# A change to a kernel

A Trainium2 kernel in raw Bass. Each change is traced through the code before it is run; then its result is given, and at the end why.

## The inputs

From the reference program:

~~~python
D_MODEL = 1024
BATCH = 1
SEQ = 512
DEPTH = 2
DEC_BATCH = 8
DEC_SEQ = 4
PAST_LEN = 1024
PAGE_SIZE = 128
N_MIXERS = 2
N_NSA = (DEPTH + 1) // 2
N_ML = DEPTH // 2
NSA_HEADS = 16
NSA_KV_HEADS = 4
NSA_HPG = NSA_HEADS // NSA_KV_HEADS
HEAD_DIM = D_MODEL // NSA_HEADS
CMP_LEN = 32
CMP_STRIDE = 16
CMP_HID = HEAD_DIM
SEL_BLK = 64
SEL_TOPK = 16
WINDOW = 512
Q_BLK = 128
FORCE_BONUS = 1e4
NSA_Q_W = NSA_HEADS * HEAD_DIM
NSA_KV_W = NSA_KV_HEADS * HEAD_DIM
NSA_IN = NSA_Q_W + 6 * NSA_KV_W + 3 * NSA_HEADS
ML_HEADS = 8
ML_DQK = D_MODEL // (2 * ML_HEADS)
ML_DV = D_MODEL // ML_HEADS
ML_CHUNK = 64
ML_QK_W = ML_HEADS * ML_DQK
ML_V_W = ML_HEADS * ML_DV
ML_IN = 2 * ML_QK_W + 2 * ML_V_W + 2 * ML_HEADS
D_FF = 4 * D_MODEL
CONV_W = 3
RMS_EPS = 1e-6
MASK_NEG = -1e30
kernel_name = "nsa_mlstm_hybrid_decode_step"
~~~

The reference program's inputs, by name, type and shape:

~~~text
x_prompt: float32 [1, 512, 1024]
x_sample: float32 [8, 4, 1024]
cache_nsa_kv: float32 [1, 80, 128, 4, 4, 64]
cache_nsa_win: float32 [1, 8, 512, 2, 4, 64]
state_mlstm_C: float32 [1, 8, 8, 128, 64]
state_mlstm_n: float32 [1, 8, 8, 64]
state_mlstm_m: float32 [1, 8, 8]
state_ffn_conv: float32 [2, 8, 2, 8192]
page_table: int32 [8, 8]
norm_g: float32 [2, 4, 1024]
w_nsa_in: float32 [1, 1024, 2608]
w_nsa_out: float32 [1, 1024, 1024]
w_cmp1: float32 [1, 2, 32, 64, 64]
w_cmp2: float32 [1, 2, 64, 64]
cmp_pos: float32 [1, 32, 2, 64]
w_ml_in: float32 [1, 1024, 3088]
b_ml_gate: float32 [1, 2, 8]
ml_head_norm: float32 [1, 1024]
w_ml_out: float32 [1, 1024, 1024]
w_ffn_up: float32 [2, 1024, 8192]
ffn_conv_w: float32 [2, 3, 8192]
ffn_conv_b: float32 [2, 8192]
w_ffn_down: float32 [2, 4096, 1024]
~~~

## The kernel

This version passes the check below. Parts that the changes do not touch are left out, as marked.

~~~python
from contextlib import ExitStack
import concourse.bass as bass
import numpy as np
from concourse import mybir
F32 = mybir.dt.float32
I32 = mybir.dt.int32
ALU = mybir.AluOpType
ACT = mybir.ActivationFunctionType
AX = mybir.AxisListType.X
P = 128
D = 1024
KT = D // P
SEQ = 512
NB, NS = 8, 4
SMP = NB * NS
T = SEQ + SMP
HALF = T // 2
FF = 4096
# ... lines 19 to 32 left out
RING = 4
SLOT = KT * 256
def tables():
# ... lines 36 to 69 left out
    for name, a in t.items():
        at[name] = (c, a.shape[0], a.shape[1])
        out[:a.shape[0], c:c + a.shape[1]] = a
        c += a.shape[1]
    return out, at
class Chain:
    def __init__(self, eng, sem, base=0):
        self.eng, self.sem, self.base, self.k = eng, sem, base, 0
    def link(self, ins):
        self.k += 1
        ins.then_inc(self.sem, 1)
        self.eng.wait_ge(self.sem, self.base + self.k)
M_Q = 0
# ... lines 83 to 102 stand in the diff
        return M_Q + 2 * (k + 1)
    if k < W_AO:
# ... lines 105 to 112 stand in the diff
        return M_MV + 5 * ((k - W_ML - 4) // 2 + 1)
    if k < W_MO:
        return M_MOG + 2 * (k - W_ML - 8 + 1)
    return M_MO + 2 * (k - W_MO + 1)
def loaded(k):
    return 16 * (k // RING + Q_LOADS + (AO_LOADS - 1 if k >= W_AO else 0))
def trunk(nc, A, O, at, n_const):
    ctx = ExitStack()
    with ctx:
        def sb(name, width, dt=F32, rows=P):
            return ctx.enter_context(nc.sbuf_tensor(name, [rows, width], dt))
        def sem(name):
# ... lines 125 to 131 stand in the diff
        R = ring[:, :].rearrange("p (s k c) -> p s k c", s=RING, k=KT)
        NG = sb("NG", 64)
        CW = sb("CW", 384)
        CB = sb("CB", 128)
        HN = sb("HN", 8)
        POS = sb("POS", 32)
        WG = sb("WG", KT * 64)[:, :].rearrange("p (k c) -> p k c", k=KT)
        ones = sb("ones", P)
        eps = sb("eps", 1)
        turn = sb("turn", 2)
        RT = sb("RT", T)
        RR = sb("RR", T)
        PT_I = sb("PT_I", PAGES * NB, I32, 1)
        ARENA = 30900
        arena = sb("arena", ARENA)
# ... lines 147 to 151 left out
        def area(start):
            place = [start]
# ... lines 154 to 161 left out
        ZT = arena[:, ARENA - KT * T:ARENA].rearrange("p (k t) -> p k t", k=KT)
# ... lines 163 to 175 left out
        CT = a(3 * 512, "p (s g c j) -> p s g c j", s=3, g=4, c=2)
# ... lines 177 to 186 left out
        BC = a(248, "p (g i j) -> p g i j", g=2, i=4)
# ... lines 188 to 191 left out
        ST = a(4 * 4, "p (s c) -> p s c", s=4)
        b_ = area(ct_at)
        KS = b_(1024, "p (r t) -> p r t", r=2)
        VS = b_(1024, "p (r i c) -> p r i c", r=2, i=4)
# ... lines 196 to 199 left out
        RCW, RCB = x_(384, "p (i c) -> p i c", i=3), x_(128)
        f = area(0)
        YT = f(32 * T, "p (k t) -> p k t", k=32)
        U = f(4 * 562, "p (s c) -> p s c", s=4)
# ... lines 204 to 210 stand in the diff
        SEL = [ring[:, i * 4096:(i + 1) * 4096].rearrange("p (g c) -> p g c", g=PAGES) for i in range(2)]
        s_ = area(0)
        WB = [s_(2048, "p (i c) -> p i c", i=4) for _ in range(2)]
        KTW = s_(1024, "p (g t) -> p g t", g=2)
        SPT = s_(15 * ROWS, "p (j r) -> p j r", j=15)
        assert s_.place[0] <= 4 * KVW
        s_ = area(scratch_at)
        KTB = s_(2048, "p (g t) -> p g t", g=2)
        SS = SP_ = s_(1664)
        SOA = s_(2 * NB * ROWS, "p (g b r) -> p g b r", g=2, b=NB)
        QB = [s_(2 * ROWS, "p (g r) -> p g r", g=2) for _ in range(2)]
        SST, PCN, AT, NEWB, SE = s_(12), s_(64), s_(64), s_(32), s_(60)
        m_ = area(0)
        QM = m_(4 * T, "p (n t) -> p n t", n=4)
        KM = m_(4 * T, "p (n t) -> p n t", n=4)
# ... lines 226 to 234 left out
        TK = m_(120, "p (i q h) -> p i q h", i=5, q=3)
# ... lines 236 to 238 left out
        MP, DC, GB, DCT = m_(12, rows=MLH), m_(12, rows=MLH), m_(2, rows=MLH), m_(8, rows=MLH)
# ... lines 240 to 255 left out
        s_x, s_par, s_wg, s_w1, s_pt = sem("s_x"), sem("s_par"), sem("s_wg"), sem("s_w1l"), sem("s_pt")
        s_w = [sem(f"s_ring{i}") for i in range(RING)]
        s_cst, s_xp, s_xe = sem("s_cst"), sem("s_xp"), sem("s_xe")
        s_sq, s_ss, s_rt, s_nrm = sem("s_sq"), sem("s_ss"), sem("s_rt"), sem("s_nrm")
        s_dc, s_gth = sem("s_dc"), sem("s_gth")
        s_mm = sem("s_mm")
        s_qe, s_kve, s_ge, s_tk, s_tke = sem("s_qe"), sem("s_kve"), sem("s_ge"), sem("s_tk"), sem("s_tke")
# ... lines 263 to 269 stand in the diff
        s_rowe, s_tkm, s_tkv, s_ktm, s_kwv, s_rd = (
            sem(n) for n in ("s_rowe", "s_tkm", "s_tkv", "s_ktm", "s_kwv", "s_rd"))
        s_c0, s_c0t, s_c0e, s_n0t, s_qx, s_cth = (sem(n) for n in ("s_c0", "s_c0t", "s_c0e", "s_n0t", "s_qx", "s_cth"))
        s_ma, s_md1, s_mex, s_md2, s_min, s_mi1, s_mit, s_md3, s_md4 = (
            sem(n) for n in ("s_ma", "s_md1", "s_mex", "s_md2", "s_min", "s_mi1", "s_mit", "s_md3", "s_md4"))
        s_ms, s_mrt, s_hv, s_mt, s_mo = (sem(n) for n in ("s_ms", "s_mrt", "s_hv", "s_mt", "s_mo"))
        s_kb, s_cu, s_cn, s_nu, s_nn, s_cst2 = (sem(n) for n in ("s_kb", "s_cu", "s_cn", "s_nu", "s_nn", "s_cst2"))
        s_cp, s_cpe, s_mlo, s_cso = (sem(n) for n in ("s_cp", "s_cpe", "s_mlo", "s_cso"))
        s_kvp, s_cjz, s_cjp, s_cj = sem("s_kvp"), sem("s_cjz"), sem("s_cjp"), sem("s_cj")
        s_sl = [sem("s_sl0"), sem("s_sl1")]
        s_bp, s_bpe, s_ctp, s_cte, s_cm, s_t1, s_t2, s_gl, s_kc, s_kce = (
            sem(n) for n in ("s_bp", "s_bpe", "s_ctp", "s_cte", "s_cm", "s_t1", "s_t2", "s_gl", "s_kc", "s_kce"))
        s_stg, s_qk, s_tt, s_nm, s_ex, s_sc, s_tp, s_te, s_pv, s_ot, s_nc = (
            sem(n) for n in ("s_stg", "s_qk", "s_tt", "s_nm", "s_ex", "s_sc", "s_tp", "s_te", "s_pv", "s_ot", "s_nc"))
        s_qb, s_ktp, s_kte, s_sqk, s_snm, s_sex, s_pcn, s_at, s_ate, s_imp = (
# ... lines 285 to 291 stand in the diff
        NU = len(UNITS)
        CUTS, ACT_CUTS = (2, 3), (1, 6)
        KC0 = {0: 1600, 1: 0, 2: 1056}
        def unit_width(br, i):
            return NCMP_P if br == 0 else (i + 1) * P
        def turned(a_):
            for l2 in range(2):
                for g2 in range(2):
                    dst = CT[64 * l2:64 * l2 + 64, a_ % 3].rearrange("p g c j -> p g (c j)")[:, g2:4:2, :]
                    src = PS[64 * g2:64 * g2 + 64, a_ % 2, 256 * l2:256 * l2 + 256]
                    yield dst, src.rearrange("p (g x) -> p g x", g=2)
# ... lines 303 to 332 left out
        def nsa_pe(pe):
# ... lines 334 to 430 left out
            def sample(i2, bb, more):
# ... lines 432 to 446 left out
                for q in range(6):
                    if q >= 2:
                        pe.wait_ge(s_kte, b6 + (q - 1))
                    for j in range(4):
                        src = (SEL[bb][:, 4 * (q % 2) + j, (q // 2) * P:(q // 2 + 1) * P] if q < 4
# ... lines 452 to 534 left out
            def gelu(e1):
                act.wait_ge(s_t2, e1 + 1)
                for c in range(2):
                    last = nc.scalar.activation(GL[0:HD, c, :, 0:NCMP], T2[0:HD, c, :, 0:NCMP], ACT.Gelu_apprx_tanh,
                                                bias=BP[0:HD, c:c + 1])
                last.then_inc(s_gl, 1)
# ... lines 541 to 843 left out
            def chunk(bank, r, mc):
                for k in range(KT):
                    for hf in range(2):
                        last = mm(PS[:, bank + hf, 0:HALF], R[:, r, k, mc * P:(mc + 1) * P],
                                  HT[:, k, hf * HALF:(hf + 1) * HALF], start=(k == 0), stop=(k == KT - 1))
                return last
# ... lines 850 to 1001 left out
        def ml_act(act):
# ... lines 1003 to 1049 left out
            for u in range(16):
# ... lines 1051 to 1054 left out
                if c:
                    act.wait_ge(s_mt, c)
                    act.wait_ge(s_md4, u + 1)
                    for h2 in range(2):
                        last = nc.scalar.activation(NUM[:, (c + 1) % 2, 2 * n + h2, :],
                                                    PS[:, 2 + u % 2, h2 * W129:(h2 + 1) * W129], ACT.Copy,
                                                    scale=TK[:, c, 0, 2 * n + h2:2 * n + h2 + 1])
# ... lines 1062 to 1071 left out
        def ml_dve(dve, chain):
            v = nc.vector
            tt = v.tensor_tensor
# ... lines 1075 to 1102 left out
            for m in range(10):
                pr, i = divmod(m, 5)
# ... lines 1105 to 1156 left out
            def norm_heads(j):
# ... lines 1158 to 1164 left out
                for h in range(MLH):
                    last = v.tensor_tensor_reduce(out=SQH[0:rows, h, :], in0=num[:, h, 0:DV], in1=num[:, h, 0:DV],
                                                  scale=1.0, scalar=0.0, op0=ALU.mult, op1=ALU.add,
# ... lines 1168 to 1177 left out
            def gated(j):
                i = 4 if j == 0 else j - 1
                t0, rows = TILES[i]
                dve.wait_ge(s_mt, j + 1)
                for h in range(MLH):
                    v.scalar_tensor_tensor(out=OT[:, h, t0:t0 + rows],
                                           in0=PS[:, 6 + h // 4, (h % 4) * P:(h % 4) * P + rows],
                                           scalar=HN[:, h:h + 1], in1=OS[:, h, t0:t0 + rows],
                                           op0=ALU.mult, op1=ALU.mult).then_inc(s_mo, 1)
# ... lines 1187 to 1197 left out
            def add_intra(u):
# ... lines 1199 to 1204 left out
                ps = PS[:, 4 + u % 2, 0:2 * W129].rearrange("p (h v) -> p h v", h=2)
# ... lines 1206 to 1213 left out
            for u in range(16):
# ... lines 1215 to 1221 left out
                for h2 in range(2):
                    rows = slice(64 * h2, 64 * h2 + 64)
                    ps = PS[rows, 2 + u % 2, 260:260 + W129]
# ... lines 1225 to 1242 left out
        def ml_pool(pool):
# ... lines 1244 to 1271 left out
            with nc.allow_non_contiguous_dma(reason="512 sums change places"):
                for h2 in range(2):
                    pool.dma_start(O["mlstm_n_prompt"][0, 0].rearrange("(n h) d -> h d n", h=2)[h2],
                                   CS[64 * h2:64 * h2 + 64, :, h2, DV]).then_inc(s_mlo, 16)
            pool.wait_ge(s_cpe, 1)
            pool.dma_start(O["mlstm_C_prompt"][0, 0].rearrange("(n h) v d -> v n h d", h=2)
# ... lines 1278 to 1283 stand in the diff
        w_up = [A["w_ffn_up"][i].rearrange("(k p) c -> p k c", p=P) for i in range(DEPTH)]
        w_dn = [A["w_ffn_down"][i].rearrange("(g k p) c -> g p k c", p=P, k=KT) for i in range(DEPTH)]
        w_ml = A["w_ml_in"][0].rearrange("(k p) c -> p k c", p=P)
        w_mo = A["w_ml_out"][0].rearrange("(k p) c -> p k c", p=P)
        def halves(ap, n=T):
            return ap.rearrange("p (h c) -> p h c", h=2)
        @block.sync
        def _(sp):
            def slot(k, src):
                r = k % RING
                if k >= RING:
                    sp.wait_ge(s_mm, freed(k - RING))
# ... lines 1296 to 1326 left out
            for k in range(4):
                kk = W_AO + k
                sp.wait_ge(s_mm, freed(kk - RING))
                sp.wait_ge(s_spv, NB + 2)
                for gp in range(2):
                    for g2 in range(2):
                        sp.dma_start(R[64 * g2:64 * g2 + 64, kk % RING, 4 * gp:4 * gp + 4, :],
                                     w_out_rows[2 * gp + g2, :, :, k * 256:(k + 1) * 256].rearrange("h d c -> d h c"))\
                            .then_inc(s_w[kk % RING], 16)
# ... lines 1336 to 1353 stand in the diff
                slot(W_MO + k, w_mo[:, :, k * 256:(k + 1) * 256])
            ffn_loads(1)
        @block.tensor
        def _(pe):
            mm, tr = nc.tensor.matmul, nc.tensor.transpose
            def arrived(k):
                pe.wait_ge(s_w[k % RING], loaded(k))
            def setup():
                pe.wait_ge(s_x, 48)
                for g in range(10):
                    i, hf = divmod(g, 2)
# ... lines 1365 to 1399 left out
            def chunk(bank, lhs, src, normed=None):
                for k in range(KT):
                    if normed is not None:
                        pe.wait_ge(s_nrm, normed + k + 1)
                    for hf in range(2):
                        last = mm(PS[:, bank + hf, 0:HALF], lhs(k), src[:, k, hf * HALF:(hf + 1) * HALF],
                                  start=(k == 0), stop=(k == KT - 1))
                return last
# ... lines 1408 to 1454 left out
            def out_product(w0, m0, z0, ready):
                for s, n in ready:
                    pe.wait_ge(s, n)
                for m in range(8):
                    if m % 2 == 0:
                        arrived(w0 + m // 2)
                    if m >= 4:
                        pe.wait_ge(s_z, z0 + m - 3)
                    r = (w0 + m // 2) % RING
                    chunk(2 * (m % 4), lambda k: R[:, r, k, (m % 2) * P:(m % 2 + 1) * P], OT).then_inc(s_mm, 1)
            def ffn(l):
                pe.wait_ge(s_sil, 16 * (l + 1))
                for g in range(2):
                    for c in range(32):
                        cc = 32 * g + c
# ... lines 1470 to 1505 stand in the diff
                    for c in range(4):
                        last = tr(PS[0:18, 2 + g % 6, c * P:(c + 1) * P], UL[:, 4 * g + c, :], ident)
                    last.then_inc(s_sop, 1)
            def turn_back():
                pe.wait_ge(s_nrm, 60)
                pe.wait_ge(s_soe, 32)
                for g in range(10):
                    i, hf = divmod(g, 2)
                    if g == 1:
                        pe.wait_ge(s_nrm, 64)
# ... lines 1516 to 1541 left out
        def _(act):
            copy = nc.scalar.copy
# ... lines 1544 to 1551 left out
            def root(idx):
# ... lines 1553 to 1555 left out
                nc.scalar.activation(halves(RT[:, :]), PS[:, 0:2, 0:HALF], ACT.Sqrt, bias=eps[:, 0:1],
                                     scale=1.0 / D).then_inc(s_rt, 1)
            def project():
                for n in range(8):
# ... lines 1560 to 1562 left out
                    nc.scalar.activation(halves(QT[:, n, :]), PS[:, 2 * (n % 4):2 * (n % 4) + 2, 0:HALF], ACT.Copy,
                                         scale=HD ** -0.5).then_inc(s_qe, 1)
                for i, (t0, rows) in enumerate(TILES):
                    act.wait_ge(s_mm, M_GATE + i + 1)
                    nc.scalar.activation(G[0:rows, i, :], PS[0:rows, (15 + i) % 8, 0:48], ACT.Sigmoid).then_inc(s_ge, 1)
            def out_copies(m0):
                for m in range(8):
                    act.wait_ge(s_mm, m0 + m + 1)
                    copy(halves(ZT[:, m, :]), PS[:, 2 * (m % 4):2 * (m % 4) + 2, 0:HALF]).then_inc(s_z, 1)
            def ffn(l):
# ... lines 1573 to 1601 stand in the diff
                    copy(SO[:, g * 512:(g + 1) * 512], PS[0:18, 2 + g % 6, :]).then_inc(s_soe, 1)
            def turn_back():
                for g in range(10):
                    i, hf = divmod(g, 2)
                    rows = TILES[i][1]
                    act.wait_ge(s_fp, g + 1)
                    copy(YR[0:rows, i, hf * 512:(hf + 1) * 512], PS[0:rows, g % 8, :]).then_inc(s_fe, 1)
# ... lines 1609 to 1639 left out
        def _(dve):
            v = nc.vector
            chain = Chain(dve, s_dc)
            def setup():
                for g in range(10):
                    i, hf = divmod(g, 2)
# ... lines 1646 to 1656 left out
            def scaled(idx, src, dst, add):
# ... lines 1658 to 1671 left out
                done = [0]
# ... lines 1673 to 1686 left out
            def project():
                m = 0
                for pr in range(3):
                    for i, (t0, rows) in enumerate(TILES):
                        dve.wait_ge(s_mm, M_KV + m + 1)
                        dst = KVP[:, i, pr * 512:(pr + 1) * 512] if i < 4 else KVS[0:SMP, pr * 512:(pr + 1) * 512]
                        v.tensor_copy(dst, PS[0:rows, m % 8, :]).then_inc(s_kve, 1)
                        m += 1
                m = 20
                for q in range(4):
                    dve.wait_ge(s_tk, q + 1)
                    v.tensor_copy(KTS[:, q // 2, q % 2, 0:SEQ], PS[:, m % 8, :]).then_inc(s_tke, 1)
                    m += 1
# ... lines 1700 to 1745 stand in the diff
        def _(pool):
            g = nc.gpsimd
            g.memset(ones[:, :], 1.0)
            g.memset(eps[:, :], EPS).then_inc(s_cst, 1)
# ... lines 1750 to 1766 left out
            with nc.allow_non_contiguous_dma(reason="1536 gates change places"):
                for s in range(NS):
                    pool.dma_start(GS[HEADS * s:HEADS * (s + 1), :, :],
                                   gsc.rearrange("(b s) (h r) -> s h b r", s=NS, r=3)[s]).then_inc(s_gsi, 16)
# ... lines 1771 to 1799 stand in the diff
                pool.dma_start(so, SO[2:18, :]).then_inc(s_soo, 16)
            ffn(0)
            pool.wait_ge(s_soo, 32)
# ... lines 1803 to 1820 left out
def kernel(**inputs):
# ... lines 1822 to 1826 left out
    A = {name[3:]: nc.dram_tensor(name, a.shape, mybir.dt.from_np(a.dtype), kind="ExternalInput").ap()
# ... lines 1828 to 1832 left out
~~~

## The check

Each version is built for the chip and then run in the instruction-level simulator with its race detector on. The run must end, and the outputs must be finite and agree with the reference within bounds. A version can fail by a data race, a semaphore race, a deadlock, NaN or inf, wrong values, a read of memory that it has not written, or a refusal by the build. The simulator fills memory that was never written with NaN and refuses most reads of bytes that still belong to an earlier tile.

## Change 1, to the kernel above

~~~diff
--- before.py
+++ after.py
@@ -83,20 +83,23 @@
 M_KV = M_Q + 8
 M_GATE = M_KV + 15
 M_AO = M_GATE + 5
-M_UP = [M_AO + 8, 0]
-M_DN = [M_UP[0] + 64, 0]
+M_DN = [M_AO + 8, 0]
 M_MG = M_DN[0] + 16
 M_ML = M_MG + 1
 M_MV = M_ML + 8
 M_MOG = M_MV + 10
 M_MO = M_MOG + 8
-M_UP[1] = M_MO + 8
-M_DN[1] = M_UP[1] + 64
+M_DN[1] = M_MO + 8
 W_Q, W_KV, W_AO = 0, 4, 10
-W_ML = W_AO + 4 + 48
+W_ML = W_AO + 4 + 32
 W_MO = W_ML + 12
 W_UP = [W_AO + 4, W_MO + 4]
-W_DN = [W_UP[0] + 32, W_UP[1] + 32]
+FU = 32
+FD = 16
+DN_RING = (2, 3, 0)
+DN_LOADS = (6, 5, 5)
+DN_ORDER = [(d, j) for ds in ((0, 1),) for js in ((0, 1, 2), (3, 4, 5, 6)) for d in ds for j in js]
+DN_ORDER += [(d, j) for d in range(2, FD) for j in range(7)]
 Q_LOADS, AO_LOADS = 4, 4
 def freed(k):
     if k < W_KV:
@@ -105,8 +108,8 @@
         return M_KV + 5 * ((k - W_KV) // 2 + 1)
     if k < W_UP[0]:
         return M_AO + 2 * (k - W_AO + 1)
-    if W_DN[0] <= k < W_ML:
-        return M_DN[0] + k - W_DN[0] + 1
+    if W_ML - RING <= k < W_ML:
+        return M_DN[0] + (16, 14, 15, 16)[k - W_ML + RING]
     if W_ML <= k < W_ML + 4:
         return M_ML + 2 * (k - W_ML + 1)
     if k < W_ML + 8:
@@ -125,7 +128,8 @@
             return ctx.enter_context(nc.semaphore(name))
         PS = ctx.enter_context(nc.psum_tensor("PS", [P, 8, 512], F32))
         XT = sb("XT", KT * T)[:, :].rearrange("p (k t) -> p k t", k=KT)
-        HT = sb("HT", KT * T)[:, :].rearrange("p (k t) -> p k t", k=KT)
+        HTF = sb("HT", KT * T)
+        HT = HTF[:, :].rearrange("p (k t) -> p k t", k=KT)
         OT = HT
         CONST = sb("CONST", n_const)
         ring = sb("ring", RING * SLOT)
@@ -204,7 +208,29 @@
         CV = f(4 * 560, "p (s c) -> p s c", s=4)
         UB = f(64 * 16, "p (c r) -> p c r", c=64)
         UL = f(64 * 18, "p (c r) -> p c r", c=64)
-        assert f.place[0] <= ARENA - KT * T
+        free0 = f.place[0]
+        assert free0 + 2476 <= ARENA - KT * T
+        quad = lambda ap: ap.rearrange("p (k t) -> p k t", t=HALF)
+        WS = [arena[:, free0:free0 + 1536].rearrange("p (s k c) -> p s k c", s=3, k=4),
+              CONST[:, P:P + 1536].rearrange("p (s k c) -> p s k c", s=3, k=4)]
+        XS = arena[:, ARENA - KT * T:ARENA - KT * T + 12 * HALF].rearrange("p (s k t) -> p s k t", s=3, k=4)
+        z0_ = ARENA - KT * T + 12 * HALF
+        P1T = [RT[:, 0:HALF], RT[:, HALF:T]]
+        Q7T = [RR[:, 0:HALF], RR[:, HALF:T]]
+        Q5T = [arena[:, z0_:z0_ + HALF], arena[:, z0_ + HALF:z0_ + 2 * HALF]]
+        u0_ = 32 * T
+        YS2 = [quad(arena[:, u0_ + i * 4 * HALF:u0_ + (i + 1) * 4 * HALF]) for i in range(4)]
+        YS3 = [quad(HTF[:, i * 4 * HALF:(i + 1) * 4 * HALF]) for i in range(4)]
+        YS4 = [[(0, quad(arena[:, u0_ + 16 * HALF:u0_ + 20 * HALF]))],
+               [(0, quad(ring[:, SLOT:SLOT + 4 * HALF]))],
+               [(0, quad(ring[:, SLOT + 4 * HALF:SLOT + 7 * HALF])),
+                (3, quad(arena[:, free0 + 1536:free0 + 1536 + HALF]))],
+               [(0, quad(arena[:, free0 + 1536 + HALF:free0 + 1536 + 3 * HALF])),
+                (2, quad(CONST[:, P + 1536:P + 1536 + 2 * HALF]))]]
+        def y_sum4(kg, k):
+            for k0, ap in YS4[kg][::-1]:
+                if k >= k0:
+                    return ap[:, k - k0, :]
         SI = arena[0:16, KT * T:KT * T + 8192]
         SO = arena[0:18, KT * T:KT * T + 8192]
         YR = arena[:, 13000:13000 + 5 * D].rearrange("p (i c) -> p i c", i=5)
@@ -263,7 +289,11 @@
         s_kvo, s_gso, s_gsi = sem("s_kvo"), sem("s_gso"), sem("s_gsi")
         s_z = sem("s_z")
         s_sil, s_sip, s_sie = sem("s_sil"), sem("s_sip"), sem("s_sie")
-        s_ue, s_pad, s_cvd, s_gel, s_y, s_ul = (sem(n) for n in ("s_ue", "s_pad", "s_cvd", "s_gel", "s_y", "s_ul"))
+        s_pad, s_cvd, s_gel, s_y, s_ul = (sem(n) for n in ("s_pad", "s_cvd", "s_gel", "s_y", "s_ul"))
+        s_pr, s_ev, s_ac, s_su, s_xs, s_c1, s_cva = (
+            sem(n) for n in ("s_pr", "s_ev", "s_ac", "s_su", "s_xs", "s_c1", "s_cva"))
+        s_ys, s_dp, s_da, s_de = (sem(n) for n in ("s_ys", "s_dp", "s_da", "s_de"))
+        s_dw = [sem(f"s_down{i}") for i in range(3)]
         s_ubw = sem("s_ubw")
         s_mst, s_gte, s_qke, s_ve, s_oe, s_lg, s_row = (
             sem(n) for n in ("s_mst", "s_gte", "s_qke", "s_ve", "s_oe", "s_lg", "s_row"))
@@ -285,7 +315,6 @@
             sem(n) for n in ("s_qb", "s_ktp", "s_kte", "s_sqk", "s_snm", "s_sex", "s_pcn", "s_at", "s_ate", "s_imp"))
         s_ssc, s_stp, s_ste, s_spv, s_so, s_sc2, s_ots = (
             sem(n) for n in ("s_ssc", "s_stp", "s_ste", "s_spv", "s_so", "s_sc2", "s_ots"))
-        s_cc = sem("s_cc")
         s_sop, s_soe, s_soo = sem("s_sop"), sem("s_soe"), sem("s_soo")
         s_fp, s_fe, s_fo = sem("s_fp"), sem("s_fe"), sem("s_fo")
         UNITS = [(i, g2, br) for i in (0, 2, 3, 1) for g2 in range(2) for br in range(3)]
@@ -1278,6 +1307,19 @@
                            .rearrange("v n h d -> v (n h) d"),
                            CO.rearrange("p n h d -> p (n h) d")).then_inc(s_mlo, 16)
             pool.wait_ge(s_mlo, 80)
+        def up_slots(l, g):
+            k0 = W_UP[l] + 4 * (g // 4) + 2 * (g % 4 // 2)
+            return k0, k0 + 1
+        def up_blocks(l, g):
+            ka, kg = up_slots(l, g)
+            c = slice((g % 2) * P, (g % 2) * P + P)
+            a_, g_ = R[:, ka % RING], R[:, kg % RING]
+            return g_[:, 0:4, c], g_[:, 4:8, c], a_[:, 0:4, c], a_[:, 4:8, c]
+        def down_blocks(d):
+            w = R[:, DN_RING[d % 3]]
+            return w[:, 0:4, 0:P], w[:, 4:8, 0:P], w[:, 0:4, P:256], w[:, 4:8, P:256]
+        def down_loaded(l, d):
+            return 16 * (d // 3 + 1 + l * DN_LOADS[d % 3])
         block = ctx.enter_context(nc.Block())
         w_in = A["w_nsa_in"][0].rearrange("(k p) c -> p k c", p=P)
         w_out_rows = A["w_nsa_out"][0].rearrange("(g h d) c -> g h d c", g=GROUPS, h=HPG)
@@ -1336,18 +1378,22 @@
             def ffn_loads(l):
                 sp.wait_ge(s_ss, 3 + 4 * l)
                 sp.dma_start(SI, A["state_ffn_conv"][l].rearrange("b r c -> (b r) c")).then_inc(s_sil, 16)
-                with sp.Fori(0, 8) as i:
-                    for j in range(4):
-                        k0 = W_UP[l] + j
-                        sp.wait_ge(s_mm, i * 8 + (M_UP[l] - 8 + (3, 4, 7, 8)[j]))
-                        col = i * 512 + ((j // 2) * 256 + (j % 2) * FF)
-                        sp.dma_start(R[:, k0 % RING], w_up[l][:, :, bass.ds(col, 256)]).then_inc(s_w[k0 % RING], 16)
-                with sp.Fori(0, 4) as i:
-                    for j in range(4):
-                        k0 = W_DN[l] + j
-                        sp.wait_ge(s_mm, i * 4 + (M_DN[l] - 3 + j))
-                        sp.dma_start(R[:, k0 % RING], w_dn[l][j, :, :, bass.ds(i * 256, 256)])\
-                            .then_inc(s_w[k0 % RING], 16)
+                for k in range(32):
+                    k0 = W_UP[l] + k
+                    i, j = divmod(k, 4)
+                    if i == 0:
+                        sp.wait_ge(s_mm, (M_AO, M_MO)[l] + 2 * (j + 1))
+                    else:
+                        sp.wait_ge(s_pr, 7 * (FU * l + 4 * (i - 1) + (2, 2, 4, 4)[j]))
+                    col = i * 512 + (j // 2) * 256 + (j % 2) * FF
+                    sp.dma_start(R[:, k0 % RING], w_up[l][:, :, col:col + 256]).then_inc(s_w[k0 % RING], 16)
+                for d in range(FD):
+                    if d < 3:
+                        sp.wait_ge(s_pr, 7 * (FU * l + (30, 30, 32)[d]))
+                    else:
+                        sp.wait_ge(s_mm, M_DN[l] + d - 2)
+                    sp.dma_start(R[:, DN_RING[d % 3]], w_dn[l][d % 4, :, :, (d // 4) * 256:(d // 4 + 1) * 256])\
+                        .then_inc(s_dw[d % 3], 16)
             ffn_loads(0)
             ml_loads(sp, slot)
             for k in range(4):
@@ -1470,36 +1516,105 @@
                         last = tr(PS[:, 2 + g, c * 16:(c + 1) * 16], SI[:, cc * P:(cc + 1) * P], ident[0:16, 0:16])
                     last.then_inc(s_sip, 1)
                 pe.wait_ge(s_sie, 2 * (l + 1))
-                with pe.Fori(0, 8) as i:
-                    for w in range(4):
-                        pr, mc = divmod(w, 2)
-                        for ag in range(2):
-                            k0 = W_UP[l] + 2 * pr + ag
-                            if mc == 0:
-                                pe.wait_ge(s_w[k0 % RING], i * 16 + loaded(k0))
-                            pe.wait_ge(s_ue, i * 8 + (2 * w + ag + 1 + 68 * l))
-                            last = chunk(4 * mc + 2 * ag,
-                                         lambda k: R[:, k0 % RING, k, mc * P:(mc + 1) * P], HT,
-                                         8 * (2 + 4 * l) if w == 0 and ag == 0 else None)
-                            last.then_inc(s_mm, 1)
-                pe.wait_ge(s_y, 32 * (l + 1))
-                pe.wait_ge(s_ue, 68 * l + 68)
-                with pe.Fori(0, 2) as it:
-                    for cp in range(2):
-                        pe.wait_ge(s_z, it * 4 + (16 * l + 8 - 2 + 2 * cp))
-                        for kg in range(4):
-                            k0 = W_DN[l] + 4 * cp + kg
-                            pe.wait_ge(s_w[k0 % RING], it * 32 + loaded(k0))
-                            for mc in range(2):
-                                for k in range(KT):
-                                    for hf in range(2):
-                                        last = mm(PS[:, 4 * cp + 2 * mc + hf, 0:HALF],
-                                                  R[:, k0 % RING, k, mc * P:(mc + 1) * P],
-                                                  YT[:, 8 * kg + k, hf * HALF:(hf + 1) * HALF],
-                                                  start=(kg == 0 and k == 0), stop=(kg == 3 and k == KT - 1))
-                            last.then_inc(s_mm, 1)
+                def product(bank, lhs, rhs, first, done):
+                    for k in range(4):
+                        last = mm(PS[:, bank, 0:HALF], lhs[:, k, :], rhs(k), start=(first and k == 0),
+                                  stop=(done and k == 3))
+                    return last
+                b11 = lambda k: HT[:, k, 0:HALF]
+                b21 = lambda k: HT[:, 4 + k, 0:HALF]
+                b22 = lambda k: HT[:, 4 + k, HALF:T]
+                t1 = lambda k: HT[:, k, HALF:T]
+                t2, t3, t4 = (lambda k: XS[:, 0, k, :]), (lambda k: XS[:, 1, k, :]), (lambda k: XS[:, 2, k, :])
+                for g in range(FU):
+                    u = FU * l + g
+                    bank = lambda j: (7 * g + j) % 8
+                    a11, a12, a21, a22 = up_blocks(l, g)
+                    s2, s3, s4 = (WS[g % 2][:, q] for q in range(3))
+                    su = 4 * (u + FD * l)
+                    if g % 2 == 0:
+                        for k in up_slots(l, g):
+                            arrived(k)
+                    if g >= 2:
+                        pe.wait_ge(s_ev, 7 * (u - 2) + 7)
+                    elif g == 0:
+                        pe.wait_ge(s_nrm, 8 * (2 + 4 * l) + 4)
+                    product(bank(0), a11, b11, True, True).then_inc(s_pr, 1)
+                    pe.wait_ge(s_su, su + 1)
+                    if g:
+                        pe.wait_ge(s_ac, 3 * (u - 1) + 1)
+                    else:
+                        pe.wait_ge(s_xs, 4 * l + 1)
+                    product(bank(1), s3, t3, True, True).then_inc(s_pr, 1)
+                    pe.wait_ge(s_su, su + 2)
+                    if g:
+                        pe.wait_ge(s_ac, 3 * (u - 1) + 2)
+                    else:
+                        pe.wait_ge(s_xs, 4 * l + 2)
+                    product(bank(2), a21, t1, True, True).then_inc(s_pr, 1)
+                    if g:
+                        pe.wait_ge(s_ac, 3 * (u - 1) + 3)
+                    product(bank(3), a12, b21, True, True).then_inc(s_pr, 1)
+                    pe.wait_ge(s_su, su + 3)
+                    if g:
+                        pe.wait_ge(s_ev, 7 * (u - 1) + 1)
+                    else:
+                        pe.wait_ge(s_xs, 4 * l + 3)
+                    product(bank(4), s2, t2, True, True).then_inc(s_pr, 1)
+                    if g:
+                        pe.wait_ge(s_ev, 7 * (u - 1) + 2)
+                    else:
+                        pe.wait_ge(s_xs, 4 * l + 4)
+                    product(bank(5), a22, t4, True, True).then_inc(s_pr, 1)
+                    pe.wait_ge(s_su, su + 4)
+                    if g:
+                        pe.wait_ge(s_ev, 7 * (u - 1) + 6)
+                    product(bank(6), s4, b22, True, True).then_inc(s_pr, 1)
+                def bank_free(cp, j):
+                    u = FU * (l + 1)
+                    if cp == 0 and j == 0:
+                        pe.wait_ge(s_ev, 7 * (u - 1))
+                    elif cp == 0 and j <= 3:
+                        pe.wait_ge(s_ac, 3 * (u - 1) + j)
+                    elif cp == 0:
+                        pe.wait_ge(s_ev, 7 * (u - 1) + (1, 2, 6)[j - 4])
+                    elif cp == 1 and j == 0:
+                        pe.wait_ge(s_ev, 7 * u)
+                    else:
+                        c, q = divmod(7 * cp + j - 8, 7)
+                        c += 4 * l
+                        if q in (0, 3, 4):
+                            pe.wait_ge(s_da, 3 * c + (1, 0, 0, 2, 3)[q])
+                        else:
+                            pe.wait_ge(s_de, 7 * c + (0, 1, 6, 0, 0, 2, 7)[q])
+                for d, j in DN_ORDER:
+                    cp, kg = divmod(d, 4)
+                    a11, a12, a21, a22 = down_blocks(d)
+                    s2, s3, s4 = (WS[d % 2][:, q] for q in range(3))
+                    su = 4 * (FU + d + (FU + FD) * l)
+                    ys = 16 * l + 4 * kg
+                    if j == 0:
+                        pe.wait_ge(s_dw[d % 3], down_loaded(l, d))
+                        if d < 4:
+                            pe.wait_ge(s_y, FU * l + 8 * (kg + 1))
+                    if kg == 0:
+                        bank_free(cp, j)
+                    if d < 4 and j >= 3:
+                        pe.wait_ge(s_ys, ys + j - 2)
+                    if j >= 2 and j != 6:
+                        pe.wait_ge(s_su, su + (0, 0, 4, 1, 2, 3)[j])
+                    lhs = (a11, a12, s4, s3, a21, s2, a22)[j]
+                    rhs = (lambda k: YT[:, 8 * kg + k, 0:HALF], lambda k: YT[:, 8 * kg + 4 + k, 0:HALF],
+                           lambda k: YT[:, 8 * kg + 4 + k, HALF:T], lambda k: YS3[kg][:, k, :],
+                           lambda k: YT[:, 8 * kg + k, HALF:T], lambda k: YS2[kg][:, k, :],
+                           lambda k: y_sum4(kg, k))[j]
+                    last = product((7 * cp + j) % 8, lhs, rhs, kg == 0, kg == 3)
+                    if j == 6:
+                        last.then_inc(s_mm, 1)
+                    elif kg == 3:
+                        last.then_inc(s_dp, 1)
             def state_rows(l):
-                pe.wait_ge(s_ul, 68 * (l + 1))
+                pe.wait_ge(s_ul, 64 * (l + 1))
                 for g in range(16):
                     if g >= 6:
                         pe.wait_ge(s_soe, 16 * l + g - 5)
@@ -1573,29 +1688,42 @@
                 for g in range(2):
                     act.wait_ge(s_sip, 2 * l + g + 1)
                     copy(UB[:, 32 * g:32 * (g + 1), :].rearrange("p c r -> p (c r)"), PS[:, 2 + g, :]).then_inc(s_sie, 1)
-                with act.Fori(0, 8) as i:
-                    for w in range(4):
-                        mc = w % 2
-                        for ag in range(2):
-                            u = U[:, 2 * mc + ag, :]
-                            act.wait_ge(s_mm, i * 8 + (M_UP[l] + 2 * w + ag + 1))
-                            act.wait_ge(s_cvd, i * 8 + (2 * w + ag + 1 + 68 * l))
-                            act.wait_ge(s_ul, i * 8 + (2 * w + ag + 1 + 68 * l))
-                            bank = 4 * mc + 2 * ag
-                            copy(u[:, 2:2 + HALF], PS[:, bank, 0:HALF])
-                            copy(u[:, 2 + HALF:2 + SEQ], PS[:, bank + 1, 0:SEQ - HALF])
-                            copy(u[:, 514:562].rearrange("p (b s) -> p b s", b=NB)[:, :, 2:6],
-                                 PS[:, bank + 1, SEQ - HALF:HALF].rearrange("p (b s) -> p b s", b=NB))\
-                                .then_inc(s_ue, 1)
-                        act.wait_ge(s_cvd, i * 8 + (2 * w + 1 + 4 + 68 * l))
-                        nc.scalar.activation(CV[:, 2 * mc, :], CV[:, 2 * mc, :], ACT.Gelu_apprx_tanh).then_inc(s_gel, 1)
-                with act.Fori(0, 2) as it:
-                    for cp in range(2):
-                        act.wait_ge(s_mm, it * 8 + (M_DN[l] + 4 * cp + 4))
-                        for mc in range(2):
-                            bank = 4 * cp + 2 * mc
-                            copy(halves(ZT[:, bass.ds(it * 4 + (2 * cp + mc), 1), :].rearrange("p a t -> p (a t)")),
-                                 PS[:, bank:bank + 2, 0:HALF]).then_inc(s_z, 1)
+                cw = CW[:, :].rearrange("p (l j c) -> p l j c", l=2, j=3)
+                cb = CB[:, :].rearrange("p (l c) -> p l c", l=2)
+                def newest(g):
+                    u = FU * l + g
+                    for ag in range(2):
+                        n = g + 32 * ag
+                        act.wait_ge(s_ev, 7 * u + 6 + ag)
+                        act.wait_ge(s_pad, 2 * u + ag + 1)
+                        if g >= 2:
+                            act.wait_ge(s_y, u - 1)
+                        nc.scalar.activation(CV[:, 2 * (g % 2) + ag, :], U[:, 2 * (g % 2) + ag, 2:562], ACT.Identity,
+                                             bias=cb[:, l, n:n + 1], scale=cw[:, l, 2, n:n + 1]).then_inc(s_c1, 1)
+                def gelu(g):
+                    act.wait_ge(s_cvd, 2 * (FU * l + g) + 1)
+                    nc.scalar.activation(CV[:, 2 * (g % 2), :], CV[:, 2 * (g % 2), :], ACT.Gelu_apprx_tanh)\
+                        .then_inc(s_gel, 1)
+                for g in range(FU):
+                    u = FU * l + g
+                    if g:
+                        newest(g - 1)
+                    for j, dst in enumerate((P1T, Q7T, Q5T)):
+                        act.wait_ge(s_pr, 7 * u + j + 1)
+                        copy(dst[g % 2], PS[:, (7 * g + j) % 8, 0:HALF]).then_inc(s_ac, 1)
+                    if g:
+                        gelu(g - 1)
+                newest(FU - 1)
+                gelu(FU - 1)
+                for cp in range(4):
+                    c = 4 * l + cp
+                    if cp:
+                        act.wait_ge(s_de, 7 * c)
+                    else:
+                        act.wait_ge(s_ev, 7 * FU * (l + 1))
+                    for j, dst in ((0, P1T[0]), (3, Q7T[0]), (4, P1T[1])):
+                        act.wait_ge(s_dp, 6 * c + j + 1)
+                        copy(dst, PS[:, (7 * cp + j) % 8, 0:HALF]).then_inc(s_da, 1)
             def state_rows(l):
                 for g in range(16):
                     act.wait_ge(s_sop, 16 * l + g + 1)
@@ -1700,46 +1828,169 @@
                 dve.wait_ge(s_tk, 5)
                 v.tensor_copy(KTS[:, :, :, SEQ:T].rearrange("p r g t -> p (r g) t"),
                               PS[:, m % 8, 0:4 * SMP].rearrange("p (q t) -> p q t", q=4)).then_inc(s_tke, 1)
+            tt, add, sub = v.tensor_tensor, ALU.add, ALU.subtract
+            def weight_sums(l, g, part):
+                blocks = up_blocks(l, g) if g < FU else down_blocks(g - FU)
+                a11, a12, a21, a22 = blocks
+                s2, s3, s4 = (WS[g % 2][:, q] for q in range(3))
+                n = 4 * (g + (FU + FD) * l)
+                if part == 0:
+                    if g >= FU:
+                        dve.wait_ge(s_dw[(g - FU) % 3], down_loaded(l, g - FU))
+                    else:
+                        for k in up_slots(l, g):
+                            dve.wait_ge(s_w[k % RING], loaded(k))
+                    if FU + 2 <= g:
+                        dve.wait_ge(s_mm, M_DN[l] + g - FU - 1)
+                    elif g >= 2:
+                        dve.wait_ge(s_pr, 7 * (FU * l + g - 1))
+                    tt(s3, a11, a21, sub).then_inc(s_su, 1)
+                    tt(a21, a21, a22, add).then_inc(s_su, 1)
+                else:
+                    dve.wait_ge(s_su, n + 2)
+                    tt(s2, a21, a11, sub).then_inc(s_su, 1)
+                    dve.wait_ge(s_su, n + 3)
+                    tt(s4, a12, s2, sub).then_inc(s_su, 1)
+            def token_sums(l):
+                dve.wait_ge(s_nrm, 8 * (3 + 4 * l))
+                b11, b12, b21, b22 = HT[:, 0:4, 0:HALF], HT[:, 0:4, HALF:T], HT[:, 4:8, 0:HALF], HT[:, 4:8, HALF:T]
+                tt(XS[:, 1], b22, b12, sub).then_inc(s_xs, 1)
+                tt(b12, b12, b11, sub).then_inc(s_xs, 1)
+                dve.wait_ge(s_xs, 4 * l + 2)
+                tt(XS[:, 0], b22, b12, sub).then_inc(s_xs, 1)
+                dve.wait_ge(s_xs, 4 * l + 3)
+                tt(XS[:, 2], b21, XS[:, 0], sub).then_inc(s_xs, 1)
+            def hidden_sums(l, kg):
+                h1, h2 = YT[:, 8 * kg:8 * kg + 4, :], YT[:, 8 * kg + 4:8 * kg + 8, :]
+                n = 16 * l + 4 * kg
+                tt(YS3[kg], h2[:, :, HALF:T], h1[:, :, HALF:T], sub).then_inc(s_ys, 1)
+                tt(h1[:, :, HALF:T], h1[:, :, HALF:T], h1[:, :, 0:HALF], sub).then_inc(s_ys, 1)
+                dve.wait_ge(s_ys, n + 2)
+                tt(YS2[kg], h2[:, :, HALF:T], h1[:, :, HALF:T], sub).then_inc(s_ys, 1)
+                dve.wait_ge(s_ys, n + 3)
+                for k0, ap in YS4[kg]:
+                    k1 = k0 + ap.shape[1]
+                    last = tt(ap, h2[:, k0:k1, 0:HALF], YS2[kg][:, k0:k1, :], sub)
+                last.then_inc(s_ys, 1)
             def ffn(l):
                 cw = CW[:, :].rearrange("p (l j c) -> p l j c", l=2, j=3)
-                cb = CB[:, :].rearrange("p (l c) -> p l c", l=2)
-                with dve.Fori(0, 8) as i:
-                    fc = Chain(dve, s_cc, i * 16 + 128 * l)
-                    for w in range(4):
-                        mc = w % 2
+                rest = HALF - SMP
+                def second_half(dst, a_, b_):
+                    tt(dst[:, 2 + HALF:2 + SEQ], a_[:, 0:rest], b_[:, 0:rest], add)
+                    part = lambda ap: ap[:, rest:HALF].rearrange("p (b s) -> p b s", b=NB)
+                    return tt(dst[:, 514:562].rearrange("p (b s) -> p b s", b=NB)[:, :, 2:6], part(a_), part(b_), add)
+                def middle(g):
+                    u = FU * l + g
+                    dve.wait_ge(s_pr, 7 * u + 4)
+                    dve.wait_ge(s_ac, 3 * u + 1)
+                    if g >= 2:
+                        dve.wait_ge(s_ul, 2 * (u - 1))
+                    tt(U[:, 2 * (g % 2) + 1, 2:2 + HALF], P1T[g % 2], PS[:, (7 * g + 3) % 8, 0:HALF], add)                        .then_inc(s_ev, 1)
+                def inner(g):
+                    u = FU * l + g
+                    p1, q7, q5 = P1T[g % 2], Q7T[g % 2], Q5T[g % 2]
+                    dve.wait_ge(s_pr, 7 * u + 5)
+                    tt(p1, p1, PS[:, (7 * g + 4) % 8, 0:HALF], add).then_inc(s_ev, 1)
+                    dve.wait_ge(s_ev, 7 * u + 2)
+                    dve.wait_ge(s_ac, 3 * u + 3)
+                    tt(q7, q7, p1, add).then_inc(s_ev, 1)
+                    tt(p1, p1, q5, add).then_inc(s_ev, 1)
+                    dve.wait_ge(s_ev, 7 * u + 3)
+                    second_half(U[:, 2 * (g % 2), :], q7, q5).then_inc(s_ev, 1)
+                def late(g):
+                    u = FU * l + g
+                    dve.wait_ge(s_pr, 7 * u + 6)
+                    dve.wait_ge(s_ev, 7 * u + 4)
+                    tt(U[:, 2 * (g % 2), 2:2 + HALF], Q7T[g % 2], PS[:, (7 * g + 5) % 8, 0:HALF], add).then_inc(s_ev, 1)
+                    dve.wait_ge(s_pr, 7 * u + 7)
+                    second_half(U[:, 2 * (g % 2) + 1, :], P1T[g % 2], PS[:, (7 * g + 6) % 8, 0:HALF]).then_inc(s_ev, 1)
+                def convolved(g):
+                    u = FU * l + g
+                    for tap in (1, 0):
                         for ag in range(2):
-                            u, c = U[:, 2 * mc + ag, :], CV[:, 2 * mc + ag, :]
-                            n = i * 4 + (w + 32 * ag)
-                            dve.wait_ge(s_ue, i * 8 + (2 * w + ag + 1 + 4 + 68 * l))
-                            dve.wait_ge(s_pad, i * 8 + (2 * w + ag + 1 + 64 * l))
-                            fc.link(v.tensor_scalar(c, u[:, 2:562], cw[:, l, 2, bass.ds(n, 1)], cb[:, l, bass.ds(n, 1)],
-                                                    ALU.mult, ALU.add))
-                            fc.link(v.scalar_tensor_tensor(out=c, in0=u[:, 1:561], scalar=cw[:, l, 1, bass.ds(n, 1)],
-                                                           in1=c, op0=ALU.mult, op1=ALU.add))
-                            v.scalar_tensor_tensor(out=c, in0=u[:, 0:560], scalar=cw[:, l, 0, bass.ds(n, 1)],
-                                                   in1=c, op0=ALU.mult, op1=ALU.add).then_inc(s_cvd, 1)
-                        dve.wait_ge(s_cvd, i * 8 + (2 * w + 2 + 4 + 68 * l))
-                        dve.wait_ge(s_gel, i * 4 + (w + 1 + 32 * l))
-                        ca, cg = CV[:, 2 * mc, :], CV[:, 2 * mc + 1, :]
-                        y = YT[:, bass.ds(i * 4 + w, 1), :].rearrange("p a t -> p (a t)")
-                        v.tensor_tensor(y[:, 0:SEQ], ca[:, 0:SEQ], cg[:, 0:SEQ], ALU.mult)
-                        v.tensor_tensor(y[:, SEQ:T].rearrange("p (b s) -> p b s", b=NB),
-                                        ca[:, 512:560].rearrange("p (b s) -> p b s", b=NB)[:, :, 2:6],
-                                        cg[:, 512:560].rearrange("p (b s) -> p b s", b=NB)[:, :, 2:6],
-                                        ALU.mult).then_inc(s_y, 1)
+                            n = g + 32 * ag
+                            c = CV[:, 2 * (g % 2) + ag, :]
+                            if tap:
+                                dve.wait_ge(s_c1, 2 * u + ag + 1)
+                            else:
+                                dve.wait_ge(s_cva, 2 * u + ag + 1)
+                            v.scalar_tensor_tensor(out=c, in0=U[:, 2 * (g % 2) + ag, tap:tap + 560],
+                                                   scalar=cw[:, l, tap, n:n + 1], in1=c, op0=ALU.mult, op1=ALU.add)\
+                                .then_inc(s_cva if tap else s_cvd, 1)
+                def gated(g):
+                    u = FU * l + g
+                    dve.wait_ge(s_gel, u + 1)
+                    dve.wait_ge(s_cvd, 2 * u + 2)
+                    ca, cg, y = CV[:, 2 * (g % 2), :], CV[:, 2 * (g % 2) + 1, :], YT[:, g, :]
+                    tt(y[:, 0:SEQ], ca[:, 0:SEQ], cg[:, 0:SEQ], ALU.mult)
+                    tt(y[:, SEQ:T].rearrange("p (b s) -> p b s", b=NB),
+                       ca[:, 512:560].rearrange("p (b s) -> p b s", b=NB)[:, :, 2:6],
+                       cg[:, 512:560].rearrange("p (b s) -> p b s", b=NB)[:, :, 2:6], ALU.mult).then_inc(s_y, 1)
+                for g in range(FU + 1):
+                    if g:
+                        late(g - 1)
+                    weight_sums(l, g + 1, 0)
+                    if g:
+                        convolved(g - 1)
+                    weight_sums(l, g + 1, 1)
+                    if g < FU:
+                        middle(g)
+                    if g:
+                        gated(g - 1)
+                    if g < FU:
+                        inner(g)
+                dve.wait_ge(s_y, FU * (l + 1))
+                dve.wait_ge(s_ul, 2 * FU * (l + 1))
+                for kg in range(3):
+                    hidden_sums(l, kg)
+                for part in range(2):
+                    weight_sums(l, FU + 2, part)
+                hidden_sums(l, 3)
+                def pair_out(cp):
+                    c = 4 * l + cp
+                    p1, q7, q5 = P1T[0], Q7T[0], P1T[1]
+                    ps = lambda j: PS[:, (7 * cp + j) % 8, 0:HALF]
+                    z1, z2 = ZT[:, 2 * cp, :], ZT[:, 2 * cp + 1, :]
+                    dve.wait_ge(s_da, 3 * c + 3)
+                    tt(z1[:, 0:HALF], p1, ps(1), add).then_inc(s_de, 1)
+                    dve.wait_ge(s_dp, 6 * c + 6)
+                    tt(p1, p1, ps(5), add).then_inc(s_de, 1)
+                    dve.wait_ge(s_de, 7 * c + 2)
+                    tt(q7, q7, p1, add).then_inc(s_de, 1)
+                    tt(p1, p1, q5, add).then_inc(s_de, 1)
+                    dve.wait_ge(s_de, 7 * c + 3)
+                    tt(z2[:, HALF:T], q7, q5, add).then_inc(s_de, 1)
+                    dve.wait_ge(s_de, 7 * c + 4)
+                    tt(z1[:, HALF:T], p1, ps(2), add).then_inc(s_de, 1)
+                    dve.wait_ge(s_mm, M_DN[l] + 4 * cp + 4)
+                    tt(z2[:, 0:HALF], q7, ps(6), add).then_inc(s_de, 1)
+                    dve.wait_ge(s_de, 7 * c + 7)
+                    dve.sem_inc(s_z, 2)
+                for d in range(3, FD + 1):
+                    if d < FD:
+                        for part in range(2):
+                            weight_sums(l, FU + d, part)
+                    if d % 4 == 0:
+                        pair_out(d // 4 - 1)
             setup()
             scaled(0, XT, HT, False)
             project()
             nsa_dve(dve, chain)
             dve.wait_ge(s_kvo, 16 * (1 + 2 * NB))
             scaled(1, ZT, ZT, True)
+            for part in range(2):
+                weight_sums(0, 0, part)
             scaled(2, XT, HT, False)
+            token_sums(0)
             ffn(0)
             scaled(3, ZT, ZT, True)
             scaled(4, XT, HT, False)
             ml_dve(dve, chain)
             scaled(5, ZT, ZT, True)
+            for part in range(2):
+                weight_sums(1, 0, part)
             scaled(6, XT, HT, False)
+            token_sums(1)
             ffn(1)
             scaled(7, ZT, ZT, True)
         @block.gpsimd
@@ -1771,29 +2022,26 @@
             for b in range(NB):
                 pool.dma_start(wso[b, 0:WIN - NS, :], wsi[b, NS:WIN, :]).then_inc(s_kvo, 16)
             def ffn(l):
+                g_ = nc.gpsimd
                 pool.wait_ge(s_nrm, 8 * (3 + 4 * l))
-                g.memset(U[:, :, 0:2], 0.0).then_inc(s_ubw, 1)
+                nc.gpsimd.memset(U[:, :, 0:2], 0.0).then_inc(s_ubw, 1)
                 pool.wait_ge(s_ubw, l + 1)
-                pool.sem_inc(s_ue, 4)
-                pool.sem_inc(s_cvd, 4)
-                pool.sem_inc(s_ul, 4)
                 pool.wait_ge(s_sie, 2 * (l + 1))
-                with pool.Fori(0, 8) as i:
-                    for w in range(4):
-                        mc = w % 2
-                        for ag in range(2):
-                            u = U[:, 2 * mc + ag, :]
-                            n = i * 4 + (w + 32 * ag)
-                            pool.wait_ge(s_cvd, i * 8 + (2 * w + ag + 1 + 68 * l))
-                            g.tensor_copy(u[:, 514:562].rearrange("p (b s) -> p b s", b=NB)[:, :, 0:2],
-                                          UB[:, bass.ds(n, 1), :].rearrange("p a (b r) -> p (a b) r", b=NB))\
-                                .then_inc(s_pad, 1)
-                            pool.wait_ge(s_ue, i * 8 + (2 * w + ag + 1 + 4 + 68 * l))
-                            src = u[:, 512:512 + 48].rearrange("p (b s) -> p b s", b=8)
-                            g.tensor_copy(UL[:, bass.ds(n, 1), 0:16].rearrange("p a (b r) -> p (a b) r", b=NB),
-                                          src[:, :, 0:2])
-                            g.tensor_copy(UL[:, bass.ds(n, 1), 16:18].rearrange("p a r -> p (a r)"), u[:, 560:562])\
-                                .then_inc(s_ul, 1)
+                for g in range(FU):
+                    k = FU * l + g
+                    for ag in range(2):
+                        n = g + 32 * ag
+                        if g >= 2:
+                            pool.wait_ge(s_cvd, 2 * (k - 1))
+                        g_.tensor_copy(U[:, 2 * (g % 2) + ag, 514:562].rearrange("p (b s) -> p b s", b=NB)[:, :, 0:2],
+                                       UB[:, n, :].rearrange("p (b r) -> p b r", b=NB)).then_inc(s_pad, 1)
+                    for ag in range(2):
+                        n = g + 32 * ag
+                        u = U[:, 2 * (g % 2) + ag, :]
+                        pool.wait_ge(s_ev, 7 * k + 6 + ag)
+                        g_.tensor_copy(UL[:, n, 0:16].rearrange("p (b r) -> p b r", b=NB),
+                                       u[:, 512:512 + 48].rearrange("p (b s) -> p b s", b=8)[:, :, 0:2])
+                        g_.tensor_copy(UL[:, n, 16:18], u[:, 560:562]).then_inc(s_ul, 1)
                 pool.wait_ge(s_soe, 16 * (l + 1))
                 so = O["ffn_conv_sample"][l].rearrange("b r c -> (b r) c")
                 pool.dma_start(O["ffn_conv_prompt"][l, 0], SO[0:2, :]).then_inc(s_soo, 16)
~~~

### Trace

1. Hunks in order.
 - Counts: `M_UP` and `W_DN` go; `W_ML = 46`, `W_UP = [14, 62]`; the last four `freed` slots become `M_DN[0] + (16,14,15,16)`.
 - Buffers: `WS`, `XS`, `P1T`, `Q7T`, `Q5T`, `YS2..4` are laid over arena, CONST, RT, RR, HT and ring.
 - Semaphores: `s_ue` and `s_cc` go; `s_pr`, `s_ev`, `s_ac`, `s_su`, `s_xs`, `s_c1`, `s_cva`, `s_ys`, `s_dp`, `s_da`, `s_de`, `s_dw` come.
 - SP: unrolled loads. PE: seven products per unit. ACT: newest tap, gelu, copies. DVE: sums, combining, taps 1 and 0, pair outputs. Pool: pads and UL copies, without the three `sem_inc` lines.

2. Is the algebra right? Up: `a11,a12` are gate rows and `a21,a22` the other branch; s3=a11-a21, S1=a21+a22, s2=S1-a11, s4=a12-s2; t1=b12-b11, t2=b22-t1, t3=b22-b12, t4=b21-t2. C11=P1+a12·b21 goes to the gate's first half (`middle`). U2=P1+s2t2, U3=U2+s3t3, U4=U2+S1t1. C22=U3+S1t1 and C21=U3+a22t4 go to row 0, C12=U4+s4b22 to row 1. `n = g + 32*ag` matches. In `pair_out` the products are j0=P1, j1=a12b21, j2=s4b22, j3=s3t3, j4=S1t1, j5=s2t2, j6=a22t4, and the four sums come out alike. The values hold.

3. Space. free0 = 17408+2248+2240+1024+1152 = 24072; plus 2476 is 26548 = 30900-4352, so the assert holds exactly. XS takes 3264 and Q5T ends at 30356. YS4[0] ends at 22848, inside UB (21896 to 22920) and before UL. YS3 fills HT exactly (4352). The ring pieces end at SLOT+1904, inside slot 1. The arena tail of YS4 ends at free0+2352.

4. Do ring counts agree? k=14 is slot 2, `loaded(14)=160`: four, one, four and this one make ten DMAs. Down loads count on `s_dw`, so k=46 needs 18 loads and slot 2 has had 18. Last users: slot 2 d=15 (16), slot 3 d=13 (14), slot 0 d=14 (15), slot 1 holds YS4 until d=15 (16). These are the tuple. `DN_LOADS=(6,5,5)` matches sixteen loads. Reload waits (2,2,4,4) match the units reading each pair; 30,30,32 match slots 2,3,0.

5. Can a reload overtake the DVE's weight reads? SP waits on `s_pr`, and product 6 waited `su + 4`, so all four sums precede it. For down slots `s_mm` at j=6 follows the j=2 wait on `su + 4`. Closed.

6. Banks, up. g=0 uses 0..6, g=1 uses 7,0..5, g=2 starts at 6, which g=0 j=6 held; it waits `s_ev 7*(u-2)+7`. The shifts j to j-1 wait ac 1,2,3, then ev 1,2,6, the readers of j 0,1,2,3,4,5. g=1 j=0 writes bank 7 with no wait of its own, but g=0 on this in-order queue waited for `s_xs`, after the norm and thus the last ZT copies.

7. Banks, down. g=31 holds 1..7 and g=30 j=6 bank 0. cp=0 j=0 waits 7*31, j=1..3 ac, j=4..6 ev 1,2,6; cp=1 j=0 (bank 7) waits 7u. Later products subtract 8: q=0,3,4 wait da 1,2,3; q=1,2,5,6 wait de 1,6,2,7, matching the order in `pair_out`.

8. Same-engine hazards on DVE. The Trainium skill's VectorE page says DRAIN does not make read-after-write safe. `inner`: p1 is ev 2, waited before q7; q7 is ev 3, waited before `second_half`; p1's second form is ev 4, waited in `late`. s2 waits su 2, s4 su 3. In `hidden_sums` YS2 waits ys 2, YS4 ys 3. Taps wait on `s_c1`, then `s_cva`; `gated` waits cvd 2u+2. Each read of a fresh result has its wait.

9. Temporaries. ACT overwrites `P1T[g%2]` after pr 7u+1, and that product waited for all seven evs of u-2. At g=0 RT's reader is done once norms appear; RR is written only after product 1, which waited `s_xs`. For cp>0 ACT waits `s_de 7*c`. WS[g%2] is rewritten after pr of g-2, or `s_mm M_DN+d-1`, which is d-2 complete. g=33 waits pr of 31, the reader of WS[1].

10. Cycles. At loop g=15 DVE waits pr 7*15, needing unit 14 complete; its product 6 needs ev 6 of unit 13, issued in loop 14. ACT's `newest(14)` needs ev 7 of 14, issued at the head of loop 15, and y of 12. `gated(14)` needs gelu, behind ACT's copies of unit 15, which need su(15), issued in loop 14. Loop 31 needs down load 0, after pr 30 units. Loop 32 needs pr of 31, satisfied by `late(30)` and su(31). d=2 weights need d=0 complete, with ys 1..4 already issued. `pair_out(0)` needs d=3, whose weights came earlier. No cycle.

11. Does `weight_sums(l,0)` before `scaled(2)` deadlock? It waits for up loads, and SP first waits `s_ss` 3+4l. The maker of the squares is in left-out lines; if DVE made them inside `scaled(2)`, this would hang. The printed lines do not decide it.

12. U and CV. `middle` waits `s_ul 2*(u-1)`, so Pool's reads of u-2 are over; pads wait cvd 2(k-1). ACT rewrites CV after `s_y u-1`. YS2 over U and CV waits `s_y` 32 and `s_ul` 64. YT in place: products 0 to 2 read halves not overwritten, product 4 waits ys 2.

13. Removed waits. `pool.sem_inc(s_ue, 4)` kept U writes behind `pool.wait_ge(s_mlo, 80)`. Now DVE writes WS[0] (24072) and U in layer 1 without a Pool wait, while mLSTM output DMAs may read the arena. Where CS and CO lie is left out, so the suspicion stays open.

14. CONST columns 128 to 2207 are overwritten in layer 0, and mLSTM runs afterwards. Which tables lie there is left out; only `ident` is seen used later, below column 128. It stays open too.

15. `s_z` is incremented by ACT and DVE in turn: eight each phase, DVE's behind `s_de 7*c + 7`, the phases separated by the norm. ACT Identity with bias and scale pointers and one-PSUM-input adds are legal.

16. Forecast: everything printed closes. The riskiest printed access is the DVE's in-place S1 in the ring, closed by `pe.wait_ge(s_su, su + 2)` and the reload wait on `s_pr`. The remaining risk is in arena DMAs, the CONST tables and the early weight sum, with a race the likeliest failure.

Verdict before the run: it passes the check (chance of passing: 66 in 100).

### Result

The version passed the check. It also gave the right result on a Trainium2 chip.

## Why change 1 passed

A near version deadlocked:

~~~text
DeadlockException: Deadlock detected!
simulate(): machine quiescent with 10 timeline(s) still parked — deadlock:
  Core 0: PE waits for SP, SP waits for PE.
  The program has branches, so an instruction said to be still to come may never run.
  Core 0: PE is stuck at I-3698 (EventSemaphore, just before kernel.py:1521): s_down0 (Sem147) is 0 and must be >= 16. SP I-709 (DMACopy, kernel.py:1395) would add 16, but comes 4 instructions after I-701, where SP is stuck; 11 more instructions would add to it.
[cut]
~~~

From that version to this one (the hunks that bear on the fault; 13 others are left out):

~~~diff
--- before.py
+++ after.py
@@ -95,10 +95,10 @@
 W_MO = W_ML + 12
 W_UP = [W_AO + 4, W_MO + 4]
-NU = 32
-ND = 16
+FU = 32
+FD = 16
 DN_RING = (2, 3, 0)
 DN_LOADS = (6, 5, 5)
 DN_ORDER = [(d, j) for ds in ((0, 1),) for js in ((0, 1, 2), (3, 4, 5, 6)) for d in ds for j in js]
-DN_ORDER += [(d, j) for d in range(2, ND) for j in range(7)]
+DN_ORDER += [(d, j) for d in range(2, FD) for j in range(7)]
 Q_LOADS, AO_LOADS = 4, 4
 def freed(k):
@@ -1385,10 +1385,10 @@
                         sp.wait_ge(s_mm, (M_AO, M_MO)[l] + 2 * (j + 1))
                     else:
-                        sp.wait_ge(s_pr, 7 * (NU * l + 4 * (i - 1) + (2, 2, 4, 4)[j]))
+                        sp.wait_ge(s_pr, 7 * (FU * l + 4 * (i - 1) + (2, 2, 4, 4)[j]))
                     col = i * 512 + (j // 2) * 256 + (j % 2) * FF
                     sp.dma_start(R[:, k0 % RING], w_up[l][:, :, col:col + 256]).then_inc(s_w[k0 % RING], 16)
-                for d in range(ND):
+                for d in range(FD):
                     if d < 3:
-                        sp.wait_ge(s_pr, 7 * (NU * l + (30, 30, 32)[d]))
+                        sp.wait_ge(s_pr, 7 * (FU * l + (30, 30, 32)[d]))
                     else:
                         sp.wait_ge(s_mm, M_DN[l] + d - 2)
@@ -1527,10 +1527,10 @@
                 t1 = lambda k: HT[:, k, HALF:T]
                 t2, t3, t4 = (lambda k: XS[:, 0, k, :]), (lambda k: XS[:, 1, k, :]), (lambda k: XS[:, 2, k, :])
-                for g in range(NU):
-                    u = NU * l + g
+                for g in range(FU):
+                    u = FU * l + g
                     bank = lambda j: (7 * g + j) % 8
                     a11, a12, a21, a22 = up_blocks(l, g)
                     s2, s3, s4 = (WS[g % 2][:, q] for q in range(3))
-                    su = 4 * (u + ND * l)
+                    su = 4 * (u + FD * l)
                     if g % 2 == 0:
                         for k in up_slots(l, g):
@@ -1592,10 +1592,10 @@
                     a11, a12, a21, a22 = down_blocks(d)
                     s2, s3, s4 = (WS[d % 2][:, q] for q in range(3))
-                    su = 4 * (NU + d + (NU + ND) * l)
+                    su = 4 * (FU + d + (FU + FD) * l)
                     ys = 16 * l + 4 * kg
                     if j == 0:
                         pe.wait_ge(s_dw[d % 3], down_loaded(l, d))
                         if d < 4:
-                            pe.wait_ge(s_y, NU * l + 8 * (kg + 1))
+                            pe.wait_ge(s_y, FU * l + 8 * (kg + 1))
                     if kg == 0:
                         bank_free(cp, j)
@@ -1721,6 +1721,6 @@
                         act.wait_ge(s_de, 7 * c)
                     else:
-                        act.wait_ge(s_ev, 7 * NU * (l + 1))
-                    for j, dst in ((0, P1T[0]), (3, Q7T[0]), (4, Q5T[0])):
+                        act.wait_ge(s_ev, 7 * FU * (l + 1))
+                    for j, dst in ((0, P1T[0]), (3, Q7T[0]), (4, P1T[1])):
                         act.wait_ge(s_dp, 6 * c + j + 1)
                         copy(dst, PS[:, (7 * cp + j) % 8, 0:HALF]).then_inc(s_da, 1)
@@ -1934,20 +1934,20 @@
                         convolved(g - 1)
                     weight_sums(l, g + 1, 1)
-                    if g < NU:
+                    if g < FU:
                         middle(g)
                     if g:
                         gated(g - 1)
-                    if g < NU:
+                    if g < FU:
                         inner(g)
-                dve.wait_ge(s_y, NU * (l + 1))
-                dve.wait_ge(s_ul, 2 * NU * (l + 1))
+                dve.wait_ge(s_y, FU * (l + 1))
+                dve.wait_ge(s_ul, 2 * FU * (l + 1))
                 for kg in range(3):
                     hidden_sums(l, kg)
                 for part in range(2):
-                    weight_sums(l, NU + 2, part)
+                    weight_sums(l, FU + 2, part)
                 hidden_sums(l, 3)
                 def pair_out(cp):
                     c = 4 * l + cp
-                    p1, q7, q5 = P1T[0], Q7T[0], Q5T[0]
+                    p1, q7, q5 = P1T[0], Q7T[0], P1T[1]
                     ps = lambda j: PS[:, (7 * cp + j) % 8, 0:HALF]
                     z1, z2 = ZT[:, 2 * cp, :], ZT[:, 2 * cp + 1, :]
~~~

The easiest break was a name. The printed kernel sets `NU = len(UNITS)` inside `trunk`; `UNITS` has 4 * 2 * 3 = 24 entries. The near version also had a module-level `NU = 32`, but code inside `trunk` gets the local 24. This is Python scoping, read from the code.

There, PE's unit loop makes 24 * 7 = 168 increments of `s_pr`. SP still unrolls 32 up loads. At k=28 (i=7, j=0) it waits for 7 * (24 + 2) = 182, which never comes in layer 0. PE goes on to the down phase and waits for `s_down0` >= 16. The message names that cycle; it does not name SP's semaphore, so the 182 is likely. SP's d=0 load comes after up loads 28 to 31, which fits "4 instructions after". In the passing version `FU = 32` gives 224 increments, which reaches every layer-0 wait of SP (the largest is 7 * 32 = 224), and no printed line rebinds `FU` or `FD`.

The same edit also moves a temporary. `Q5T[0]` starts at column 29812, which is `ZT[:, 6, 0:HALF]`. At cp=3 `pair_out` writes `z1[:, 0:HALF]` there before reading `q5`. With `P1T[1]`, in `RT`, nothing overlaps. The old choice would likely give wrong values; not run.

The trace in hindsight. One reason in step 4 is false: ring slot 1 holds only `YS4[1]` and part of `YS4[2]`, last read at d=13 and d=14, while d=15 has kg=3 and reads `YS4[3]` in the arena and CONST. The wait for 16 is therefore one product group later than needed, which is harmless. The other numbers of step 4 and those of steps 3, 6, 7 and 9 recount correctly, and step 10's wait order holds with 32 units. The trace never asked whether a new constant met a local name, which the near run shows to be the main risk. Nor did it compare `q5` with `z1` in the last pair. Step 16 chose the in-place S1 as riskiest, a sound closure but not this risk.

Steps 11, 13 and 14 rested on left-out lines. The simulator pass settles for that run that the early weight sum does not hang, that no race was reported on the arena and that the overwritten CONST columns did no visible harm. The chip result separately shows right values in its run.

To carry over. When a change adds module-level constants used inside a large function, look for a local binding of the same name and recount loops and waits with the value actually seen. When a temporary shares an output buffer, compare its columns with the last trip's writes.
